# A change to a kernel

A Trainium2 kernel in Tile. Each change is traced through the code before it is run; then its result is given, and at the end why.

## The inputs

From the reference program:

~~~python
D_MODEL = 1024
BATCH = 1
SEQ = 1024
DEPTH = 2
GRID_W = 64
CTX_LEN = 256
HEAD_DIM = 64
CONV_W = 256
CONV_GROUPS = 4
CONV_K = 3
RET_HEADS = 6
RET_W = RET_HEADS * HEAD_DIM
NA_HEADS = 6
NA_W = NA_HEADS * HEAD_DIM
MIX_W = CONV_W + RET_W + NA_W
RET_CHUNK = 128
WIN_H = 8
WIN_W = 16
ROPE_BASE = 10000.0
LN_EPS = 1e-5
DEEPNORM_ALPHA = (2 * DEPTH) ** 0.25
DEEPNORM_BETA = (8 * DEPTH) ** -0.25
PROJ_SPLITS = (RET_W, RET_W, NA_W, NA_W,
               RET_W, RET_W, NA_W, NA_W,
               CONV_W, CONV_W, CONV_W, CONV_W)
PROJ_W = sum(PROJ_SPLITS)
KV_W = 2 * RET_W + 2 * NA_W
kernel_name = 'hybrid_conv_retention_natten_dit'
F32 = jnp.float32
_drawn_inputs = setup_inputs
def setup_inputs(seed: int = 0) -> dict:
    key = jax.random.key(seed)
    ks = jax.random.split(key, 14)
    nrm = jax.random.normal
    x = nrm(ks[0], (BATCH, SEQ, D_MODEL), F32)
    c = nrm(ks[1], (BATCH, D_MODEL), F32)
    ctx = nrm(ks[2], (BATCH, CTX_LEN, D_MODEL), F32)
    c_ctx = nrm(ks[3], (D_MODEL,), F32)
    w_mod = nrm(ks[4], (DEPTH, D_MODEL, 3 * D_MODEL), F32) * (0.5 * D_MODEL ** -0.5)
    b_mod = 0.01 * nrm(ks[5], (DEPTH, 3 * D_MODEL), F32)
    w_in = nrm(ks[6], (DEPTH, D_MODEL, PROJ_W), F32) * (D_MODEL ** -0.5)
    conv_w = nrm(ks[7], (DEPTH, CONV_K, CONV_W), F32) * (CONV_K ** -0.5)
    conv_b = 0.01 * nrm(ks[8], (DEPTH, CONV_W), F32)
    gamma = 1.0 - 2.0 ** (-5.0 - np.arange(RET_HEADS))
    decay_init = np.log(gamma / (1.0 - gamma)).astype(np.float32)
    ret_decay = jnp.asarray(decay_init)[None, None, :] + 0.1 * nrm(ks[9], (DEPTH, 2, RET_HEADS), F32)
    na_rpb = 0.05 * nrm(ks[10], (DEPTH, NA_HEADS, 2 * WIN_H - 1, 2 * WIN_W - 1), F32)
    w_out = nrm(ks[11], (DEPTH, MIX_W, D_MODEL), F32) * (DEEPNORM_BETA * MIX_W ** -0.5)
    ln_g = 1.0 + 0.01 * nrm(ks[12], (DEPTH, D_MODEL), F32)
    ln_b = 0.01 * nrm(ks[13], (DEPTH, D_MODEL), F32)
    return {'x': x, 'c': c, 'ctx': ctx, 'c_ctx': c_ctx, 'w_mod': w_mod, 'b_mod': b_mod,
            'w_in': w_in, 'conv_w': conv_w, 'conv_b': conv_b, 'ret_decay': ret_decay,
            'na_rpb': na_rpb, 'w_out': w_out, 'ln_g': ln_g, 'ln_b': ln_b}
def setup_inputs(seed=0):
    import zlib
    import numpy as np
    out = dict(_drawn_inputs(seed))
    spreads = {}
    factors = {'ctx': 4.059,
     'c_ctx': 3.09,
     'b_mod': 8.0,
     'conv_b': 59.599,
     'na_rpb': 200.0,
     'ln_g': 4.059,
     'ln_b': 3.871}
    for name, (base, spread) in spreads.items():
        noise = np.random.default_rng([zlib.crc32(name.encode()), seed]).standard_normal(out[name].shape)
        drawn = base * np.exp(spread * noise) if base else spread * noise
        out[name] = __import__('jax').numpy.asarray(drawn.astype(out[name].dtype))
    for name, factor in factors.items():
        out[name] = (out[name] * factor).astype(out[name].dtype)
    return out
~~~

## The kernel

This version passes the check below. Parts that the changes do not touch are left out, as marked.

~~~python
import math
from contextlib import ExitStack
import numpy as np
import concourse.bass as bass
import concourse.tile as tile
from concourse import mybir
from concourse._compat import with_exitstack
F = mybir.dt.float32
R = mybir.dt.float32r
AF = mybir.ActivationFunctionType
ALU = mybir.AluOpType
AX = mybir.AxisListType
PSUM = bass.MemoryType.PSUM
DRAM = bass.MemoryType.DRAM
DM, SEQ, CTX, DEPTH = 1024, 1024, 256, 2
TOK = SEQ + CTX
KC = DM // 128
HD = 64
ALPHA = (2 * DEPTH) ** 0.25
EPS = 1e-5
GRP = ((0, 512), (512, 512), (1024, 256))
C_RK, C_RV, C_NK, C_NV, C_RQ, C_RG, C_NQ, C_NG = [384 * i for i in range(8)]
C_CH, C_CB, C_CG, C_CZ = [3072 + 256 * i for i in range(4)]
Y_CONV, Y_RET, Y_NA = (0, 6), (1, 2, 3), (4, 5, 7)
W_OUT_ROWS = (0, 2, 3, 4, 5, 6, 1, 7)
NEG, LOW = -1.0e30, -3.0e38
RPB_W, RPB_LEN, RPB_RUN = 32, 992, 504
LAG = 2
def f32(ap):
    return ap.bitcast(F)
class Order:
    def __init__(self):
        self.t = 0.0
        self.side = []
        self.inside = False
    def start(self, gen):
        job = [gen, self.t]
        self.side.append(job)
        return job
    def step(self, job):
        self.inside = True
        try:
            wait = next(job[0])
            job[1] = self.t + wait
        except StopIteration:
            self.side.remove(job)
        self.inside = False
    def poll(self):
        if self.inside:
            return
        while True:
            due = [j for j in self.side if j[1] <= self.t]
            if not due:
                return
            self.step(due[0])
    def until(self, cond):
        while not cond():
            self.t = max(self.t, min(j[1] for j in self.side))
            self.poll()
    def finish(self, job):
        self.until(lambda: job not in self.side)
@with_exitstack
def backbone(ctx: ExitStack, tc: tile.TileContext, io):
    nc = tc.nc
    pe, act, dve, pool, sp = nc.tensor, nc.scalar, nc.vector, nc.gpsimd, nc.sync
    od = Order()
    def mm(out, lhsT, rhs, start, stop, cost):
        pe.matmul(out, lhsT, rhs, start=start, stop=stop)
        od.t += cost
        od.poll()
    const = ctx.enter_context(tc.tile_pool(name="const", bufs=1))
    wring = ctx.enter_context(tc.tile_pool(name="wring", bufs=5))
    hpool = ctx.enter_context(tc.tile_pool(name="hpool", bufs=1))
    psum = ctx.enter_context(tc.tile_pool(name="psum", bufs=1, space=PSUM))
    dram = ctx.enter_context(tc.tile_pool(name="dram", bufs=1, space=DRAM))
    def bank(tag, bufs):
        return psum.tile([128, 512], F, tag=tag, bufs=bufs, name=f"ps_{tag}")
# ... lines 78 to 81 left out
    def load_const(name, shape):
        t = const.tile(shape, F, name=f"c_{name}")
        sp.dma_start(t, io[name])
        return t
    cT = load_const("cT", [128, KC, 2])
    ident = None
    ones = const.tile([128, 128], F, name="c_ones")
    dve.memset(ones, 1.0)
    mhalf = const.tile([128, 8], F, name="mhalf")
    pool.memset(mhalf, -0.5)
    zero = const.tile([128, 1], F, name="zero")
    pool.memset(zero, 0.0)
    th = const.tile([128, KC, 2], F, name="c_th")
    act.activation(th, cT, AF.Tanh, scale=0.5)
    cs = const.tile([128, KC, 32], F, name="c_silu")
    dve.memset(cs, 0.0)
    c2 = const.tile([128, KC, 2], F, name="c_2silu")
    dve.scalar_tensor_tensor(c2, th, 1.0, cT, ALU.add, ALU.mult)
    dve.tensor_scalar(cs[:, :, 0:2], c2, 0.5, None, ALU.mult)
    def transpose(out, in_):
        pe.transpose(out, in_, ident[:in_.shape[0], :in_.shape[0]])
        od.t += 109
        od.poll()
    class Mod:
        def __init__(self, l):
            self.l = l
            self.bT = const.tile([128, 24], F, tag="bT", bufs=2, name="bT")
            sp.dma_start(self.bT, io["b_modT"][l])
            self.tab = const.tile([128, 24, 2], F, tag="mods", bufs=2, name="mods")
        def load(self, alloc, c0, w):
            out = []
            for hf in range(2):
                t = alloc()
                sp.dma_start(t, io["w_mod"][self.l, hf * 512:(hf + 1) * 512, c0:c0 + w]
                             .rearrange("(k p) c -> p k c", p=128))
                out.append(t)
            return out
        def product(self, dst, tiles, w, hf):
            for j in range(4):
                mm(dst[32 * j:32 * j + 32, :w], cs[:, 4 * hf + j, :], tiles[hf][:, j, :],
                   hf == 0, hf == 1, 80 * w // 128)
        def columns(self, ps, bank, parts):
            n = sum(k for _, k, _ in parts)
            m2 = const.tile([128, 512], F, tag="m2", name="m2")
# ... lines 126 to 130 left out
            for o, k, blk in parts:
                t = const.tile([128, 4, 2], F, tag="msum", bufs=2, name="msum")
# ... lines 133 to 136 left out
        def add_bias(self, t, k, blk):
            dve.scalar_tensor_tensor(
                self.tab[:, blk:blk + k, :], t, 1.0 if 8 <= blk < 16 else 0.0,
                self.bT[:, blk:blk + k].unsqueeze(2).to_broadcast([128, k, 2]),
                ALU.add, ALU.add)
        def background(self, blocks, tmp):
            def load(blk, kk):
                t = tmp.tile([128, 256], F, tag="wm", bufs=4, name="wm")
                sp.dma_start(t, io["w_mod"][self.l, kk * 128:(kk + 1) * 128,
                                            blk * 128:blk * 128 + 256])
                return t
# ... lines 148 to 150 left out
            for i, (blk, kk) in enumerate(todo):
# ... lines 152 to 154 left out
                if kk == 0:
                    acc = const.tile([128, 2, 256], F, tag="m2", name="acc")
# ... lines 157 to 163 left out
                if kk == KC - 1:
# ... lines 165 to 170 left out
                    m = const.tile([128, 2, 2], F, tag="msum", bufs=2, name="msum")
# ... lines 172 to 175 left out
    def split_lo(lo, raw, hi):
        flip[0] += 1
        eng = pool if flip[0] % 4 == 0 else dve
        eng.tensor_tensor(lo, raw, f32(hi), ALU.subtract)
    def wraw():
        return wring.tile([128, 512], F, tag="wr", bufs=3, name="wr")
    def split(raw, nm):
        hi = wring.tile([128, 512], R, tag="wh", name=nm + "h")
        lo = wring.tile([128, 512], R, tag="wl", name=nm + "l")
        act.copy(hi, raw)
        split_lo(lo, raw, hi)
        return hi, lo
    def w_cols(l, c0):
        t = [w_half(l, c0, hf) for hf in range(2)]
        return lambda kk, i: t[kk // 4][i][:, (kk % 4) * 128:(kk % 4 + 1) * 128]
    def w_half(l, c0, hf):
        raw = wraw()
        sp.dma_start(raw.rearrange("p (k c) -> p k c", c=128),
                     io["w_in"][l, hf * 512:(hf + 1) * 512, c0:c0 + 128]
                     .rearrange("(k p) c -> p k c", p=128))
        return split(raw, "w")
    def w_pair(l, ca, cb):
        t = []
        for q in range(4):
            raw = wraw()
            rr = raw.rearrange("p (k c) -> p k c", c=256)
            for j, c0 in enumerate((ca, cb)):
                sp.dma_start(rr[:, :, j * 128:(j + 1) * 128],
                             io["w_in"][l, q * 256:(q + 1) * 256, c0:c0 + 128]
                             .rearrange("(k p) c -> p k c", p=128))
            t.append(split(raw, "w"))
        return lambda kk, i: t[kk // 2][i][:, (kk % 2) * 256:(kk % 2 + 1) * 256]
    def new_h():
        return [[hpool.tile([128, KC, n], R, tag=f"h{j}{g}", name=f"h{j}{g}")
                 for j in range(2)] + [[]] for g, (o, n) in enumerate(GRP)]
    def ready(h, g):
        while h[g][2]:
            od.finish(h[g][2].pop())
    PASS = ((0, 0), (0, 1), (1, 0))
    def accumulate(ps, w, h, g, kks):
        n = GRP[g][1]
        ready(h, g)
        for kk in kks:
            for i, (a, b) in enumerate(PASS):
                mm(ps[:, :n], w(kk, a), h[g][b][:, kk, :], kk == 0 and i == 0,
                   kk == KC - 1 and i == 2, n / 2.37)
    def proj_T(l, c0, evac, h, groups):
        proj_Ts(l, ((c0, evac),), h, groups)
    def proj_Ts(l, units, h, groups):
        units = [(w_cols(l, c0), evac) for c0, evac in units]
        for g in groups:
            for w, evac in units:
                ps = pj()
                accumulate(ps, w, h, g, range(KC))
                evac(g, ps[:, :GRP[g][1]], GRP[g][1])
    def h_tile(h, mods, t, xz, tmp):
# ... lines 232 to 235 left out
        for hf in range(2):
# ... lines 237 to 247 left out
            act.copy(hi, ht)
            pool.tensor_tensor(lo, ht, f32(hi), ALU.subtract)
            yield 1000
    def decay_tables(l, tmp):
        x = tmp.tile([128, 12], F, tag="dk", bufs=8, name="dk")
        sp.dma_start(x, io["decay"][l:l + 1, :].to_broadcast([128, 12]))
        pos1 = tmp.tile([128, 128], F, tag="pos1", bufs=1, name="pos1")
        pos2 = tmp.tile([128, 128], F, tag="pos2", bufs=1, name="pos2")
        posq = tmp.tile([128, 128], F, tag="posq", bufs=1, name="posq")
        posk = tmp.tile([128, 2], F, tag="posk", bufs=1, name="posk")
        for t, nm in ((pos1, "pos1"), (pos2, "pos2"), (posq, "posq"), (posk, "posk")):
            sp.dma_start(t, io[nm])
        def new():
            return tmp.tile([128, 12], F, tag="dk", bufs=8, name="dk")
# ... lines 262 to 274 left out
        lg = const.tile([128, 12], F, tag="lg", name="lg")
        dve.scalar_tensor_tensor(lg, d, -2.0, ab, ALU.mult, ALU.add)
        lgs = const.tile([128, 6], F, tag="lgs", name="lgs")
        dve.tensor_copy(lgs[0:64], lg[0:64, 0:6])
        dve.tensor_copy(lgs[64:128], lg[64:128, 6:12])
        gc = const.tile([128, 2, 3], F, tag="gc", name="gc")
        lgh = lg.rearrange("p (f q h) -> p f q h", f=2, h=2)
        for hh in range(2):
            r = slice(64 * hh, 64 * hh + 64)
            act.activation(gc[r], lgh[r, :, :, hh], AF.Exp, scale=128.0)
        wka = tmp.tile([128, 6, 2], F, tag="wka", bufs=1, name="wka")
# ... lines 286 to 288 left out
        wk = const.tile([128, 6, 2], F, tag="wk", name="wk")
        act.activation(wk, wka, AF.Exp)
        D = tmp.tile([128, 6, 128], F, tag="D", bufs=1, name="D")
        Wq = tmp.tile([128, 6, 128], F, tag="Wq", bufs=1, name="Wq")
        for hh in range(6):
            tm = tmp.tile([128, 128], F, tag="dtmp", bufs=1, name="dtmp")
# ... lines 295 to 299 left out
    def gate_evac(t2, o_ap, y_block, yT, eng=None):
        def f(g, ps, n):
            o = GRP[g][0]
            t = t2("tanh")
            act.activation(t[:, :n], ps, AF.Tanh, scale=0.5)
            dve.scalar_tensor_tensor(t[:, :n], t[:, :n], 1.0, ps, ALU.add, ALU.mult)
            y = t2("ystage")
            (eng or pool).tensor_tensor(y[:, :n], t[:, :n], o_ap(g), ALU.mult)
            sp.dma_start(yT[y_block * 128:(y_block + 1) * 128, o:o + n], y[:, :n])
        return f
    def rope_evac(t2, rc, rs, dst, scale):
        def f(g, ps, n):
            o = GRP[g][0]
            if g == 2:
                act.activation(dst[:, o:o + n], ps, AF.Copy, scale=scale)
                return
            raw, sw = t2("rraw"), t2("rsw")
            act.activation(raw, ps, AF.Copy, scale=scale)
            dve.stream_shuffle(sw, raw, [(i + 16) % 32 for i in range(32)])
            pool.tensor_tensor(raw, raw, rc[:, o:o + n], ALU.mult)
            dve.tensor_tensor(sw, sw, rs[:, o:o + n], ALU.mult)
            dve.tensor_tensor(dst[:, o:o + n], raw, sw, ALU.add)
        return f
    def retention(l, h, yT, vn, ctx_q, begin):
        groups = (0, 1, 2)
        qgroups = groups if ctx_q else (0, 1)
        with ExitStack() as st:
            rp = st.enter_context(tc.tile_pool(name=f"ret{l}", bufs=2, reuse_waits="tile"))
            def t2(nm):
                return rp.tile([128, 512], F, tag="t2", bufs=7, name=nm)
            def proj_V(p, V):
                w = w_pair(l, C_RV + 128 * p, C_NV + 128 * p)
                for t in range(10):
# ... lines 333 to 336 left out
                    for kk in range(KC):
                        for i, (a, b) in enumerate(PASS):
                            mm(ps[:, :256], h[g][a][:, kk, off:off + 128], w(kk, b),
                               kk == 0 and i == 0, kk == KC - 1 and i == 2, 109)
                    sm = rp.tile([128, 2], F, tag="sm", bufs=4, name="sm")
# ... lines 342 to 348 left out
                    nv = rp.tile([128, 128], F, tag="nv", bufs=3, name="nv")
# ... lines 350 to 352 left out
                    else:
                        dst = vn[p][2 * t:2 * t + 1, :]
                        sp.dma_start(bass.AP(tensor=dst.tensor, offset=dst.offset,
                                             ap=[[128, 2], [16 * 128, 64], [1, 128]]), nv)
            def core(p, kT, qT, V, oT):
                ST = rp.tile([128, 10, 2, HD], F, tag="ST", bufs=1, name="ST")
                SS = rp.tile([128, 10, 128], F, tag="SS", bufs=1, name="SS")
                u = [ps_s(), ps_s(), ps_v()]
                def U(c):
                    return u[c // 4][:, c % 4 * 128:c % 4 * 128 + 128]
                def k_transposes(c0, nch):
# ... lines 364 to 368 left out
                    for j in range(nch):
                        c = c0 + j
                        kfb = rp.tile([128, 2, 2, HD], F, tag="kfb", bufs=5, name="kfb")
# ... lines 372 to 379 left out
                def updates(ks):
                    for c, kfb in ks:
                        for hh in range(2):
                            mm(U(c)[hh * 64:hh * 64 + 64], V[:, c, hh * HD:(hh + 1) * HD],
                               kfb[:, hh].rearrange("p f d -> p (f d)"), True, True, 141)
                def chains():
                    seqs = ([8, 9, 0, 1, 2, 3, 4, 5, 6, 7], [9, 8, 7, 6, 5, 4, 3, 2, 1, 0])
                    for fb in range(2):
                        dve.memset(ST[:, seqs[fb][0], fb], 0.0)
                    for i in range(9):
                        for fb in range(2):
                            a, b = seqs[fb][i:i + 2]
                            dve.scalar_tensor_tensor(
                                ST[:, b, fb], ST[:, a, fb], dec["gc"][:, fb, p:p + 1],
                                U(a)[:, fb * HD:(fb + 1) * HD], ALU.mult, ALU.add)
                def states(c0, n):
                    pt = ps_t()
                    for j in range(n):
                        transpose(pt[:, j * 128:(j + 1) * 128],
                                  ST[:, c0 + j].rearrange("p f d -> p (f d)"))
                    act.copy(SS[:, c0:c0 + n], pt[:, :n * 128].rearrange(
                        "p (c d) -> p c d", d=128))
# ... lines 402 to 410 left out
                def scores(g):
                    o, n = GRP[g]
                    nch = n // 128
                    qd = t2("qd")
                    dve.tensor_copy(qd[64:128, :n], qT[0:64, o:o + n])
                    dve.tensor_copy(qd[0:64, :n], qT[64:128, o:o + n])
                    res = []
                    banks = [ps_s(), ps_s()]
                    for j in range(nch):
                        cc = o + j * 128
                        for hh in range(2):
                            r0 = 64 * hh
                            mm(banks[hh][:, j * 128:(j + 1) * 128], kT[r0:r0 + 64, cc:cc + 128],
                               qT[r0:r0 + 64, cc:cc + 128], True, True, 218)
                    for hh in range(2):
                        sps = banks[hh]
                        s_sb = t2("ret_s")
                        dve.tensor_tensor(
                            s_sb[:, :n].rearrange("p (c i) -> p c i", i=128),
                            sps[:, :n].rearrange("p (c i) -> p c i", i=128),
                            dec["D"][:, 2 * p + hh, :].unsqueeze(1)
                            .to_broadcast([128, nch, 128]), ALU.mult)
                        qs = t2("ret_q")
                        for lo in (0, 64):
                            same = (lo == 0) == (hh == 0)
                            src = qT[lo:lo + 64, o:o + n] if same else qd[lo:lo + 64, :n]
                            (pool if lo else dve).tensor_tensor(
                                qs[lo:lo + 64, :n].rearrange("p (c i) -> p c i", i=128),
                                src.rearrange("p (c i) -> p c i", i=128),
                                dec["Wq"][lo:lo + 64, 2 * p + hh, :].unsqueeze(1)
                                .to_broadcast([64, nch, 128]), ALU.mult)
                        res.append((s_sb, qs))
                    return res
                def output(g, sq_in):
                    o, n = GRP[g]
                    ov = ps_v()
                    for j in range(n // 128):
                        c = o // 128 + j
                        for step in range(2):
                            for hh in range(2):
                                dst = ov[hh * 64:hh * 64 + 64, j * 128:(j + 1) * 128]
                                if step == 0:
                                    mm(dst, V[:, c, hh * HD:(hh + 1) * HD],
                                       sq_in[hh][0][:, j * 128:(j + 1) * 128], True, False, 141)
                                else:
                                    mm(dst, SS[:, c, hh * HD:(hh + 1) * HD],
                                       sq_in[hh][1][:, j * 128:(j + 1) * 128], False, True, 141)
                    act.copy(oT[:, o:o + n], ov[:, :n])
                    sq = t2("ret_sq")
                    act.activation(sq[:, :n], oT[:, o:o + n], AF.Square)
                    return sq
                def norm(g, sq):
                    o, n = GRP[g]
                    nch = n // 128
                    vps = ps_t()
                    np_ = 32 * nch
                    for j in range(nch):
                        mm(vps[32 * j:32 * j + 32, :128], selv, sq[:, j * 128:(j + 1) * 128],
                           True, True, 80)
                    ct = rp.tile([128, 128], F, tag="ct", bufs=1, name="ct")
                    dve.transpose(ct[:np_], vps[:np_, :128])
                    c8 = rp.tile([128, 4, 2], F, tag="c8", bufs=2, name="c8")
                    pool.tensor_scalar(
                        c8[:np_], ct[:np_].rearrange("p (b c) -> p b c", c=32)[:, :, 0:2],
                        1.0 / HD, EPS, ALU.mult, ALU.add)
                    r8 = rp.tile([128, 4, 2], F, tag="r8", bufs=2, name="r8")
                    pool.tensor_tensor(r8[:np_], c8[:np_], mhalf[:np_, 0:8].rearrange(
                        "p (b c) -> p b c", c=2), ALU.pow)
                    rr = rp.tile([128, 4, 2, 2], F, tag="rr", bufs=2, name="rr")
                    rh = rp.tile([128, 4, 2], R, tag="rh", bufs=2, name="rh")
                    dve.tensor_copy(rh[:np_], r8[:np_])
                    dve.tensor_copy(rr[:np_, :, 0, :], f32(rh[:np_]))
                    dve.tensor_tensor(rr[:np_, :, 1, :], r8[:np_], f32(rh[:np_]), ALU.subtract)
                    yield 6500
                    rt = ps_t()
                    transpose(rt[0:16, :np_], rr[:np_].rearrange("p b x h -> p (b x h)"))
                    r16 = rp.tile([16, 4, 128], R, tag="r16", bufs=1, name="r16")
                    dve.tensor_tensor(r16[:, :, :np_],
                                      rt[0:16, :np_].unsqueeze(1).to_broadcast([16, 4, np_]),
                                      mask16.unsqueeze(2).to_broadcast([16, 4, np_]), ALU.mult)
                    yield 2700
                    bc = ps_t()
                    mm(bc[:, :n].rearrange("p (b q) -> p b q", b=4), sel16,
                       r16[:, :, :np_], True, True, n / 2.37)
                    ov_v = oT[:, o:o + n].rearrange("p (g b t) -> p b g t", b=4, t=32)
                    dve.tensor_tensor(ov_v, ov_v,
# ... lines 497 to 500 left out
                for c0 in ((8,) if ctx_q else ()) + (0, 4):
                    states(c0, 2 if c0 == 8 else 4)
                    yield 1000
                for i, g in enumerate(order):
                    sq = output(g, sc)
                    yield 800
# ... lines 507 to 512 left out
            for p in range(3):
                tiles.append(dict(
                    kT=rp.tile([128, TOK], F, tag="kT", name="kT"),
                    qT=rp.tile([128, TOK], F, tag="qT", name="qT"),
                    V=rp.tile([128, 10, 128], F, tag="V", name="V"),
                    oT=rp.tile([128, TOK], F, tag="oT", bufs=3, name="oT")))
            rc = rp.tile([128, SEQ], F, tag="rc", bufs=1, name="rc")
            rs = rp.tile([128, SEQ], F, tag="rs", bufs=1, name="rs")
# ... lines 521 to 523 left out
            for p in range(3):
                T = tiles[p]
                k_ev = rope_evac(t2, rc, rs, T["kT"], HD ** -0.5)
                q_ev = rope_evac(t2, rc, rs, T["qT"], 1.0)
                if p == 0:
                    begin(k_ev, q_ev)
                    dec = decay_tables(l, rp)
                    proj_V(p, T["V"])
                else:
                    proj_T(l, C_RK + 128 * p, k_ev, h, groups)
                    proj_T(l, C_RQ + 128 * p, q_ev, h, qgroups)
                    proj_V(p, T["V"])
                if job is not None:
                    od.finish(job)
                job = od.start(core(p, T["kT"], T["qT"], T["V"], T["oT"]))
            for p in range(3):
                def normed(g):
                    od.until(lambda: (p, g) in done)
                    return tiles[p]["oT"][:, GRP[g][0]:GRP[g][0] + GRP[g][1]]
                proj_T(l, C_RG + 128 * p, gate_evac(t2, normed, Y_RET[p], yT),
                       h, (2, 0, 1) if ctx_q else (0, 1))
    def natten_conv(l, h, yT, vn, ctx_q, aside, w_out):
        qgroups = (2, 0, 1) if ctx_q else (0, 1)
        groups = (0, 1, 2) if ctx_q else (0, 1)
        segs = ((0, SEQ), (SEQ, TOK)) if ctx_q else ((0, SEQ),)
        with ExitStack() as st:
            gp = st.enter_context(tc.tile_pool(name=f"gate{l}", bufs=1, side="right",
                                               reuse_waits="tile"))
            np_cm = tc.tile_pool(name=f"na{l}", bufs=2, reuse_waits="tile")
            np_ = np_cm.__enter__()
            def flipped(t, o, rows):
                return bass.AP(tensor=t.tensor, offset=t[:, o:o + 1].offset,
                               ap=[list(t.ap[0]), [-8, rows], [8 * rows, 4], [-1, 8]])
            def t2(nm, dt=F):
                return gp.tile([128, 512], dt, tag="t2", bufs=4, name=nm)
            def k_evac(KS):
                def f(g, ps, n):
                    o = GRP[g][0]
                    for hh in range(2):
                        a, b = 64 * hh, 64 - 64 * hh
                        if g < 2:
                            src = ps.rearrange("p (r c) -> p c r", c=64)
                            hi, lo = (KS[x:x + 64, hh, 0:SEQ].rearrange(
                                "p (c r) -> p c r", r=16)[:, :, 8 * g:8 * g + 8] for x in (a, b))
                        else:
                            src = ps
                            hi, lo = (KS[x:x + 64, hh, o:o + n] for x in (a, b))
                        act.copy(hi, src[a:a + 64])
                        dve.tensor_tensor(lo, src[a:a + 64], f32(hi), ALU.subtract)
                return f
            def q_evac(QH, QL):
                def f(g, ps, n):
                    o = GRP[g][0]
                    qs = t2("qs")
                    if g < 2:
                        for x in range(2):
                            act.activation(flipped(qs, 256 * x + 63, 8),
                                           ps.rearrange("p (r x b c) -> p x r b c", x=2, b=4,
                                                        c=8)[:, x], AF.Copy, scale=HD ** -0.5)
                        src = qs.rearrange("p (k i) -> p k i", i=64)
                        sel = lambda t: t[:, 0:SEQ].rearrange(
                            "p (k i) -> p k i", i=128)[:, :, 64 - 64 * g:128 - 64 * g]
                    else:
                        act.activation(qs[:, :n], ps, AF.Copy, scale=HD ** -0.5)
                        src = qs[:, :n]
                        sel = lambda t: t[:, o:o + n]
                    for hh in range(2):
                        a, b = 64 * hh, 64 - 64 * hh
                        dve.tensor_copy(sel(QH[a:a + 64, hh]), src[a:a + 64])
                        act.copy(sel(QH[b:b + 64, hh]), src[a:a + 64])
                        dve.tensor_tensor(sel(QL[a:a + 64]), src[a:a + 64],
                                          f32(sel(QH[a:a + 64, hh])), ALU.subtract)
                return f
            def scores(dst, QH, QL, KS, hh, qo, ko, n):
                a = 64 * hh
                mm(dst, QH[:, hh, qo:qo + 128], KS[:, hh, ko:ko + n], True, False, n / 2.35)
                mm(dst, QL[a:a + 64, qo:qo + 128], KS[a:a + 64, hh, ko:ko + n], False, True,
                   n / 2.35)
            def col(nm):
                return np_.tile([128, 1], F, tag=nm, bufs=3, name=nm)
            def normalize(P, n, s):
                r = col("rc1")
                dve.reciprocal(r, s)
                dve.tensor_scalar(P[:, :n], P[:, :n], r, 0.5, ALU.mult, ALU.mult)
            def window(k):
                return max(k - 1, 0), 3 if 0 < k < 7 else 2
            def core(p, QH, QL, KS, oN):
                VA = np_.tile([128, 10, 128], F, tag="VA", bufs=1, name="VA")
                sp.dma_start(VA, vn[p].rearrange("(a p) d -> p a d", p=128))
                bias = []
                for hh in range(2):
                    E = t2("E")
                    rp = io["rpb"][l, 2 * p + hh]
                    sp.dma_start(E[:, :RPB_RUN], bass.AP(
                        tensor=rp.tensor, offset=rp.offset,
                        ap=[[RPB_W, 16], [1, 8], [1, RPB_RUN]]))
                    tabs = []
                    for o, nc_ in ((8, 16), (0, 24), (0, 16)):
                        B = np_.tile([128, nc_, 16], F, tag=f"B{len(tabs)}", name="B")
                        pool.tensor_tensor(
                            B, bass.AP(tensor=E.tensor, offset=E[:, o:o + 1].offset,
                                       ap=[list(E.ap[0]), [1, nc_], [RPB_W, 16]]),
                            rmask.unsqueeze(1).to_broadcast([128, nc_, 16]), ALU.add)
                        if nc_ == 24:
                            pool.tensor_tensor(B, B, cmask.unsqueeze(2)
                                               .to_broadcast([128, 24, 16]), ALU.add)
                        tabs.append(B.rearrange("p c r -> p (c r)"))
                    bias.append(tabs)
                def s_ctx(i):
                    t, hh = i // 2, i % 2
                    sc = ps_s()
                    scores(sc[:, :256], QH, QL, KS, hh, SEQ + t * 128, SEQ, 256)
                    nm = col("nm")
                    dve.tensor_reduce(nm, sc[:, :256], AX.X, ALU.max)
                    dve.tensor_scalar(nm, nm, -1.0, None, ALU.mult)
                    P = np_.tile([128, 640], F, tag="P", bufs=LAG + 2, name="P")
                    s1 = col("sa")
                    act.activation(P[:, :256], sc[:, :256], AF.Exp, bias=nm, accum_out=s1)
                    normalize(P, 256, s1)
                    return P
                def s_lat(i):
                    k, hh = i // 2, i % 2
                    k0, nt = window(k)
                    n = 128 * nt
                    B = bias[hh][(k > 0) + (k == 7)]
                    sc, sl = ps_s(), ps_s()
                    scores(sc[:, :256], QH, QL, KS, hh, k * 128, SEQ, 256)
                    scores(sl[:, :n], QH, QL, KS, hh, k * 128, k0 * 128, n)
                    m0, mx, nm = col("m0"), col("mx"), col("nm")
                    P = np_.tile([128, 640], F, tag="P", bufs=LAG + 2, name="P")
                    dve.tensor_tensor_reduce(
                        P[:, :256], sc[:, :256], zero.to_broadcast([128, 256]), 1.0, LOW,
                        ALU.add, ALU.max, m0)
                    dve.tensor_tensor_reduce(
                        P[:, 256:256 + n], sl[:, :n], B, 1.0, m0, ALU.add, ALU.max, mx)
                    dve.tensor_scalar(nm, mx, -1.0, None, ALU.mult)
                    s = col("sa")
                    act.activation(P[:, :256 + n], P[:, :256 + n], AF.Exp, bias=nm, accum_out=s)
                    normalize(P, 256 + n, s)
                    return P
                def turn(P, nt):
                    PT = np_.tile([128, 640], F, tag="PT", bufs=4, name="PT")
                    pt = ps_t()
                    for i in range(min(nt, 4)):
                        transpose(pt[:, i * 128:(i + 1) * 128], P[:, i * 128:(i + 1) * 128])
                    n = min(nt, 4) * 128
                    act.copy(PT[:, :n], pt[:, :n])
                    if nt > 4:
                        pt = ps_t()
                        transpose(pt[:, :128], P[:, 512:640])
                        dve.tensor_copy(PT[:, 512:640], pt[:, :128])
                    return PT
                def pv(ov, vals, PTs):
                    for i, v in enumerate(vals):
                        for hh in range(2):
                            mm(ov[hh * 64:hh * 64 + 64], v[:, hh * HD:(hh + 1) * HD],
                               PTs[hh][:, i * 128:(i + 1) * 128], i == 0, i == len(vals) - 1, 141)
                items = ([("c", i) for i in range(4)] if ctx_q else []) + \
                    [("l", i) for i in range(16)]
                Ps, PTs, ov = {}, {}, None
                yield 3000
                n = len(items)
                for step in range(n + LAG + 3):
                    if step < n:
                        kind, i = items[step]
                        Ps[kind, i] = s_lat(i) if kind == "l" else s_ctx(i)
                        if step == n - 1:
                            passed.add(("scores", p))
                    back = step - LAG - 2
                    if 0 <= back < n and items[back][1] % 2 == 1:
                        kind, i = items[back]
                        k = i // 2
                        pair = [PTs.pop((kind, i - 1)), PTs.pop((kind, i))]
                        vals = [VA[:, a, :] for a in (8, 9)]
                        if kind == "l":
                            k0, nt = window(k)
                            vals += [VA[:, a, :] for a in range(k0, k0 + nt)]
                        c = k % 4
                        if c == 0:
                            ov = ps_v()
                        pv(ov[:, c * 128:(c + 1) * 128], vals, pair)
                        if kind == "c" and k == 1:
                            act.copy(oN[:, SEQ:TOK], ov[:, :256])
                        elif kind == "l" and c == 3:
                            act.copy(oN[:, 0:SEQ].rearrange(
                                "p (r x b c) -> p x r b c", x=2, b=4, c=8)[:, k // 4],
                                flipped(ov, 127, 16))
                    back = step - LAG
                    if 0 <= back < n:
                        kind, i = items[back]
                        PTs[kind, i] = turn(Ps.pop((kind, i)), 2 + window(i // 2)[1] if kind == "l" else 2)
                    yield (1800 if p < 2 else 1500) if step < n else 800
            cw = const.tile([128, 2, 3], F, tag="cw", name="cw")
            cbias = const.tile([128, 2], F, tag="cbias", name="cbias")
            sp.dma_start(cw, io["conv_w"][l])
            sp.dma_start(cbias, io["conv_b"][l])
            def conv(b):
                u = gp.tile([128, TOK], F, tag="u", name="u")
                t = gp.tile([128, TOK], F, tag="cv", name="cv")
                def ev_cg(g, ps, n):
                    act.copy(u[:, GRP[g][0]:GRP[g][0] + n], ps)
                def ev_ch(g, ps, n):
                    v = u[:, GRP[g][0]:GRP[g][0] + n]
                    dve.tensor_tensor(v, v, ps, ALU.mult)
                def ev_cb(g, ps, n):
                    v = t[:, GRP[g][0]:GRP[g][0] + n]
                    dve.scalar_tensor_tensor(v, ps, 0.5, v, ALU.mult, ALU.mult)
                proj_T(l, C_CG + 128 * b, ev_cg, h, groups)
                yield
                proj_T(l, C_CH + 128 * b, ev_ch, h, groups)
                for a, e in segs:
                    dve.tensor_scalar(t[:, a:e], u[:, a:e], cw[:, b, 1:2], cbias[:, b:b + 1],
                                      ALU.mult, ALU.add)
                    dve.scalar_tensor_tensor(t[:, a + 1:e], u[:, a:e - 1], cw[:, b, 0:1],
                                             t[:, a + 1:e], ALU.mult, ALU.add)
                    dve.scalar_tensor_tensor(t[:, a:e - 1], u[:, a + 1:e], cw[:, b, 2:3],
                                             t[:, a:e - 1], ALU.mult, ALU.add)
                yield
                proj_T(l, C_CB + 128 * b, ev_cb, h, groups)
                yield
                z = (C_CZ + 128 * b, gate_evac(
                    t2, lambda g: t[:, GRP[g][0]:GRP[g][0] + GRP[g][1]], Y_CONV[b], yT,
                    dve if b else None))
                if b == 0:
                    proj_T(l, *z, h, groups)
                else:
                    proj_Ts(l, (gate(2), z), h, groups)
                yield
            def conv_units():
                for b in range(2):
                    yield from conv(b)
            cu = conv_units()
            KSs = [np_.tile([128, 2, TOK], R, tag="KS", name="KS") for _ in range(3)]
            state = {}
            def keys(p):
                proj_T(l, C_NK + 128 * p, k_evac(KSs[p]), h, (0, 1, 2))
            def queries(p):
                QH = np_.tile([128, 2, TOK], R, tag="QH", bufs=1, name="QH")
                QL = np_.tile([128, TOK], R, tag="QL", bufs=1, name="QL")
                proj_T(l, C_NQ + 128 * p, q_evac(QH, QL), h, qgroups)
                return QH, QL
            def begin(p, Q):
                oN = gp.tile([128, TOK], F, tag="oN", name="oN")
                state[p] = oN
                def run():
                    yield from core(p, *Q, KSs[p], oN)
                    passed.add(("out", p))
                    if p == 2:
                        np_cm.__exit__(None, None, None)
                        while side in od.side:
                            yield 500
                        yield from w_out()
                return od.start(run())
            def gate(p):
                def values(g):
                    od.until(lambda: ("out", p) in passed)
                    return state[p][:, GRP[g][0]:GRP[g][0] + GRP[g][1]]
                return C_NG + 128 * p, gate_evac(t2, values, Y_NA[p], yT, dve if p == 2 else None)
            passed = set()
            side = od.start(aside(gp))
            keys(0)
            job = begin(0, queries(0))
            for p in (1, 2):
                next(cu)
                next(cu)
                keys(p)
                od.until(lambda: ("scores", p - 1) in passed)
                Q = queries(p)
                proj_T(l, *gate(p - 1), h, groups)
                job = begin(p, Q)
            next(cu)
            next(cu)
            next(cu)
            next(cu)
            od.finish(job)
    mod = Mod(0)
    h = new_h()
    x1 = dram.tile([SEQ, DM], F, name="x1")
    spool_cm = tc.tile_pool(name="start", bufs=1, reuse_waits="tile")
    spool = spool_cm.__enter__()
    xs = [spool.tile([128, n // 128, DM], F, name=f"x{g}") for g, (o, n) in enumerate(GRP)]
    STAGES = ((0,), (1, 2), (3, 4), (5, 6), (7,))
    def stage_load(kks):
        w = 128 * len(kks)
        al = lambda: spool.tile([128, 4, 256], F, tag="wm0", bufs=8, name="wm0")[:, :, :w]
        tiles = [mod.load(al, c0 + 128 * kks[0], w) for c0 in (0, 1024)]
        return tiles
    def stage_x(kks):
        cols = slice(kks[0] * 128, kks[-1] * 128 + 128)
        for g, (o, n) in enumerate(GRP):
            src = (io["ctx"] if g == 2 else io["x"][o:o + n])[:, cols]
            sp.dma_start(xs[g][:, :, cols], src.rearrange("(j p) c -> p j c", p=128))
    have = set()
    def stage(kks, tiles):
        nk = len(kks)
        yield 0 if kks[0] == 0 else 2500
        ps = ps_v()
        for i in range(2):
            for hf in range(2):
                mod.product(ps[:, 128 * nk * i:128 * nk * (i + 1)], tiles[i], 128 * nk, hf)
        yield from mod.columns(ps[:, :256 * nk], ps_v,
                               ((0, nk, kks[0]), (nk, nk, 8 + kks[0])))
        for g, (o, n) in enumerate(GRP):
            v = 1 if g == 2 else 0
            for kk in kks:
                pt = ps_t()
                for j in range(n // 128):
                    transpose(pt[:, j * 128:(j + 1) * 128],
                              xs[g][:, j, kk * 128:(kk + 1) * 128])
                ht = spool.tile([128, 512], F, tag="ht", bufs=3, name="ht")
                dve.tensor_scalar(ht[:, :n], pt[:, :n], mod.tab[:, 8 + kk, v:v + 1],
                                  mod.tab[:, kk, v:v + 1], ALU.mult, ALU.add)
                act.copy(h[g][0][:, kk, :], ht[:, :n])
                (pool if kk % 2 else dve).tensor_tensor(
                    h[g][1][:, kk, :], ht[:, :n], f32(h[g][0][:, kk, :]), ALU.subtract)
                have.add((g, kk))
# ... lines 840 to 843 left out
    def first_w(u):
        return lambda kk, i: wts[u][kk // 4][i][:, (kk % 4) * 128:(kk % 4 + 1) * 128]
    def small():
        nonlocal ident
        ident = load_const("ident", [128, 128])
    def begin_stage(i):
        kks = STAGES[i]
        tiles = stage_load(kks)
        if i == 0:
            small()
        stage_x(kks)
        if 0 in kks or 4 in kks:
            for u, c0 in enumerate((C_RK, C_RQ)):
                wts[u].append(w_half(0, c0, kks[-1] // 4))
        return od.start(stage(kks, tiles))
    begin_stage(0)
    for i, kks in enumerate(STAGES):
        if i + 1 < len(STAGES):
            begin_stage(i + 1)
        if i == 1:
# ... lines 864 to 866 left out
            sel16 = const.tile([16, 128], R, name="sel16r")
# ... lines 868 to 876 left out
    def first(k_ev, q_ev):
        for g, (o, n) in enumerate(GRP):
            k_ev(g, acc_k[g][:, :n], n)
            if g < 2:
                q_ev(g, acc_q[g][:, :n], n)
        ps = pj()
        accumulate(ps, first_w(1), h, 2, range(KC))
        q_ev(2, ps[:, :CTX], CTX)
    def early(l, h):
        wk, wq = w_cols(l, C_RK), w_cols(l, C_RQ)
        todo = [(wk, 0, pj()), (wq, 0, pj()), (wk, 1, pj()), (wq, 1, ps_s())]
        for w, g, ps in todo:
            accumulate(ps, w, h, g, range(KC))
        def begin(k_ev, q_ev):
            for (w, g, ps), ev in zip(todo, (k_ev, q_ev) * 2):
                ev(g, ps[:, :512], 512)
            ps = pj()
            accumulate(ps, wk, h, 2, range(KC))
            k_ev(2, ps[:, :CTX], CTX)
        return begin
    for l in range(DEPTH):
        last = l == DEPTH - 1
        yT = dram.tile([DM, TOK], F, name=f"yT{l}")
        vn = [dram.tile([TOK, 128], F, name=f"vn{l}{p}") for p in range(3)]
        mod_l = mod
        mod_n = None if last else Mod(l + 1)
        def aside(tmp):
            yield from mod_l.background(range(16, 24, 2), tmp)
            if mod_n is not None:
                yield from mod_n.background(range(0, 16, 2), tmp)
        retention(l, h, yT, vn, not last, first)
        with ExitStack() as st:
            wo, held, op, job = [], [], None, None
            def gate_rows(v, held):
                for hf in range(2):
                    ps = ps_s()
                    dg = const.tile([128, 512], F, tag="m2", name="dg")
                    dve.tensor_tensor(
                        dg.rearrange("p (j c) -> p j c", c=128),
                        ident.unsqueeze(1).to_broadcast([128, 4, 128]),
                        mod_l.tab[:, 16 + 4 * hf:20 + 4 * hf, v:v + 1]
                        .to_broadcast([128, 4, 128]), ALU.mult)
                    yield 3000
                    mm(ps, ones, dg, True, True, 866)
                    held.append(ps)
            def gate_copy(held):
                gt = op.tile([128, DM], F, tag="gt", name="gt")
                for hf, ps in enumerate(held):
                    act.copy(gt[:, hf * 512:(hf + 1) * 512], ps)
                return gt
            def w_out():
                nonlocal op, job
                op = st.enter_context(tc.tile_pool(name=f"wo{l}", bufs=1, reuse_waits="tile"))
                wo.extend([op.tile([128, KC, 512], R, name=f"wo{i}{j}") for j in range(2)]
# ... lines 931 to 942 left out
            lp = st.enter_context(tc.tile_pool(name=f"ln{l}", bufs=2, side="right",
                                               reuse_waits="tile"))
            lng = lp.tile([128, DM], F, bufs=1, name="lng")
            lnb = lp.tile([128, DM], F, bufs=1, name="lnb")
            sp.dma_start(lng, io["ln_g"][l:l + 1, :].to_broadcast([128, DM]))
            sp.dma_start(lnb, io["ln_b"][l:l + 1, :].to_broadcast([128, DM]))
            def lt2(nm):
                return lp.tile([128, 512], F, tag="t2", name=nm)
            def load_y(t):
                ys = []
                for hf in range(2):
                    raw = wraw()
                    sp.dma_start(raw.rearrange("p (k t) -> p k t", t=128),
                                 yT[hf * 512:(hf + 1) * 512, t * 128:(t + 1) * 128]
                                 .rearrange("(k p) t -> p k t", p=128))
                    ys.append(split(raw, "y"))
                return ys
# ... lines 960 to 962 left out
            for t in range(8 if last else 10):
# ... lines 964 to 970 left out
                z = lp.tile([128, DM], F, tag="z", name="z")
                if l == 0:
                    src = (io["x"][t * 128:(t + 1) * 128] if t < 8
                           else io["ctx"][(t - 8) * 128:(t - 7) * 128])
                else:
                    src = x1[t * 128:(t + 1) * 128, :]
                sp.dma_start(z, src)
                w = 256 if last and t == 7 else 512
                stats = lp.tile([128, DM // w, 6], F, tag=f"st{w}", name="st")
                for c in range(DM // w):
                    hf, o = c * w // 512, c * w % 512
                    ps = pj()
                    for kk in range(KC):
                        yy = ys[kk // 4]
                        for i, (a, b) in enumerate(PASS):
                            mm(ps[:, :w], yy[a][:, (kk % 4) * 128:(kk % 4 + 1) * 128],
                               wo[hf][b][:, kk, o:o + w], kk == 0 and i == 0,
                               kk == KC - 1 and i == 2, w / 2.37)
# ... lines 989 to 993 left out
                mv = lp.tile([128, 2], F, tag="mv", name="mv")
                dve.bn_aggr(mv, stats)
                rstd = lp.tile([128, 1], F, tag="rstd", name="rstd")
                pool.tensor_scalar(rstd, mv[:, 1:2], EPS, 1.0, ALU.add, ALU.mult)
                pool.tensor_tensor(rstd, rstd, mhalf[:, 0:1], ALU.pow)
                for c in range(0, DM, 512):
                    cols = slice(c, c + 512)
# ... lines 1001 to 1018 left out
def _constants():
# ... lines 1020 to 1046 left out
    sign = np.tile(np.concatenate([-np.ones(nf, f), np.ones(nf, f)]), 2)
# ... lines 1048 to 1059 left out
def kernel(**inputs):
# ... lines 1061 to 1083 left out
    arrays = {k: np.ascontiguousarray(v) for k, v in arrays.items()}
    nc = _bacc.Bacc("TRN2", target_bir_lowering=False, num_devices=1)
    io = {
        k: nc.dram_tensor(f"in_{k}", v.shape, _mybir.dt.from_np(v.dtype),
# ... lines 1088 to 1090 left out
    io["out"] = nc.dram_tensor("out_0", (SEQ, DM), _mybir.dt.float32,
# ... lines 1092 to 1097 left out
~~~

## The check

Each version is built for the chip and then run in the instruction-level simulator with its race detector on. The run must end, and the outputs must be finite and agree with the reference within bounds. A version can fail by a data race, a semaphore race, a deadlock, NaN or inf, wrong values, a read of memory that it has not written, or a refusal by the build. The simulator fills memory that was never written with NaN and refuses most reads of bytes that still belong to an earlier tile. Tile gives a tile its slot at its first write; tiles of one tag take their slots in the order in which the code first writes them, while other ready work may be reordered; a deadlock over slots is found when the kernel is built.

## Change 1, to the kernel above

~~~diff
--- before.py
+++ after.py
@@ -591,14 +591,12 @@
                         a, b = 64 * hh, 64 - 64 * hh
                         dve.tensor_copy(sel(QH[a:a + 64, hh]), src[a:a + 64])
                         act.copy(sel(QH[b:b + 64, hh]), src[a:a + 64])
-                        dve.tensor_tensor(sel(QL[a:a + 64]), src[a:a + 64],
+                        dve.tensor_tensor(sel(QL[a:a + 64, hh]), src[a:a + 64],
                                           f32(sel(QH[a:a + 64, hh])), ALU.subtract)
                 return f
             def scores(dst, QH, QL, KS, hh, qo, ko, n):
-                a = 64 * hh
-                mm(dst, QH[:, hh, qo:qo + 128], KS[:, hh, ko:ko + n], True, False, n / 2.35)
-                mm(dst, QL[a:a + 64, qo:qo + 128], KS[a:a + 64, hh, ko:ko + n], False, True,
-                   n / 2.35)
+                for i, Q in enumerate((QH, QL)):
+                    mm(dst, Q[:, hh, qo:qo + 128], KS[:, hh, ko:ko + n], i == 0, i == 1, n / 2.2)
             def col(nm):
                 return np_.tile([128, 1], F, tag=nm, bufs=3, name=nm)
             def normalize(P, n, s):
@@ -753,13 +751,15 @@
                 for b in range(2):
                     yield from conv(b)
             cu = conv_units()
+            QL = np_.tile([128, 2, TOK], R, tag="QL", bufs=1, name="QL")
+            for hh in range(2):
+                pool.memset(f32(QL[64 - 64 * hh:128 - 64 * hh, hh]), 0.0)
             KSs = [np_.tile([128, 2, TOK], R, tag="KS", name="KS") for _ in range(3)]
             state = {}
             def keys(p):
                 proj_T(l, C_NK + 128 * p, k_evac(KSs[p]), h, (0, 1, 2))
             def queries(p):
                 QH = np_.tile([128, 2, TOK], R, tag="QH", bufs=1, name="QH")
-                QL = np_.tile([128, TOK], R, tag="QL", bufs=1, name="QL")
                 proj_T(l, C_NQ + 128 * p, q_evac(QH, QL), h, qgroups)
                 return QH, QL
             def begin(p, Q):
~~~

### Trace

1. The diff, hunk by hunk.
 - `q_evac`: the low part now goes to `QL[a:a + 64, hh]` instead of `QL[a:a + 64]`.
 - `scores`: the second product becomes a full 128-row matmul, `QL[:, hh, ...]` against `KS[:, hh, ...]`.
 - Allocation: `QL` goes from `[128, TOK]` per `queries(p)` to one `[128, 2, TOK]` per layer, tag `QL`, `bufs=1`, pool `np_`. Two Pool memsets zero half of it.

2. Low-part write. `QL[a:a+64, hh]` is a 64 by 1280 view, so `sel` applies as it did. Inputs `src[a:a+64]` and `QH[a:a+64, hh]` both start at partition `a`, so their quadrants agree. This closes.

3. Are all 128 rows of `QL[:, hh]` written before the read? For hh=0 the evacuation writes rows 0-63 and the memset range is `64 - 0:128 - 0`, rows 64-127. For hh=1 the evacuation writes 64-127 and the memset 0-63. The memset covers all 1280 columns. Columns 1024-1279 of the evacuated half are written only for g == 2; `s_ctx`, their only reader, runs only under `ctx_q`, when `qgroups` has 2. This closes.

4. Product. `KS` holds the high key in half `a` and the low key in half `b`. The first matmul gives qh·kh + qh·kl; the new one gives ql·kh + 0·kl. `keys` runs groups (0, 1, 2), so the other operand is finite and written. The accumulation flags stay True/False, then False/True, over the same bank region. The values are unchanged.

5. Does one `QL` for three head pairs lose data? `queries(1)` follows `od.until(lambda: ("scores", 0) in passed)`, which is set after the last `s_lat`. The matmuls of pair 0 are therefore traced before the overwrite, and Tile orders the write after those reads. The zero halves are never overwritten. `np_` is closed only after core 2. No race or slot cycle shows.

6. Memset legality: Pool writing SBUF through an fp32 view is an ordinary memory operation. The Trainium skill does not say whether a float32r operand may be produced through that view; no fault is concluded from it.

7. Space. One partition of `QL` grows from 1280·4 = 5120 to 10240 bytes. Does that fit? Pool `np_`, default `bufs=2`:
 - `KS` 2·10240 = 20480; `QH` 10240; `QL` 10240; `VA` 5120.
 - B0, B1, B2: 2·(1024 + 1536 + 1024) = 7168.
 - `P` 4·2560 = 10240; `PT` 4·2560 = 10240.
 - Five column tags (rc1, nm, sa, m0, mx) with 3 buffers, padded to 32 bytes: 480.
 - Sum 74208.

8. Pools live at the same time.
 - `gp`: `t2` 4·2048 = 8192; `u`, `cv`, `oN` 3·5120 = 15360; `wm` 4·1024 = 4096. Sum 27648.
 - `hpool`: two parts of 8·1280·4 = 40960 each, 81920.
 - `wring`: `wr` 3·2048, `wh` 5·2048, `wl` 5·2048, sum 26624.
 - With `np_`: 74208 + 27648 + 81920 + 26624 = 210400.

9. Printed tiles of `const`, without padding: cT 64, ones 512, mhalf 32, zero 4, th 64, cs 1024, c2 64, bT 192, mods 384, m2 2048, msum 64, ident 512, sel16 512, lg 48, lgs 24, gc 24, wk 48, cw 24, cbias 8: 5652. Total at least 216052.

10. The limit: the Trainium skill's SBUF page gives 224 KiB active less 16 KiB of descriptor scratch, about 208 KiB = 212992 bytes. The construction `_bacc.Bacc("TRN2", target_bir_lowering=False, num_devices=1)` shows no option that gives the scratch back. The new total is over by at least 3060 bytes. Left-out constants such as selv, mask16, rmask and cmask only add.

11. Does the count agree with the passing code? There it is 216052 - 5120 = 210932, leaving 2060 bytes for padding and the unseen constants. That fits, so the count contradicts nothing. The retention phase gives a second check: its printed large tiles come to about 96256, plus 108544 for `hpool` and `wring` and the constants, just below the same limit. Both phases appear to be packed up to 208 KiB.

12. Could lifetimes relieve it? `side="right"` places `gp` at the other end but takes the same bytes. `np_` and `gp` are open together, and `hpool`, `wring` and `const` last for the kernel. `wo` opens only after `np_cm.__exit__`, so it is not counted. Nothing is freed to pay for the 5120 bytes.

13. Weighing. Arithmetic, coverage and ordering hold. The one fault is the SBUF total, met at allocation before anything runs and on every schedule. The forecast is a refusal for lack of space; the remaining doubt is whether the builder's usable limit is really 208 KiB.

Verdict before the run: the build refuses it (chance of passing: 13 in 100).

### Result

The version was refused by the build.

~~~text
ValueError: Not enough space for pool "na0" with 72.46875 kb per partition, max_allocated=0 in MemoryType.SB. There was 68.40625 kb per partition left
  Pool allocated at kernel.py:553
  line 1094, in kernel: backbone(tc, io)
~~~

## Trying a fix

Steps 7 to 10 found it: 72.46875 kb is step 7's 74208 bytes for `na0`, against 70048 left, 4160 over. The repair must free that much in `np_`; `P` and `PT` each need only three live 2560-byte buffers, so one each goes.

~~~diff
--- before.py
+++ after.py
@@ -635,5 +635,5 @@
                     dve.tensor_reduce(nm, sc[:, :256], AX.X, ALU.max)
                     dve.tensor_scalar(nm, nm, -1.0, None, ALU.mult)
-                    P = np_.tile([128, 640], F, tag="P", bufs=LAG + 2, name="P")
+                    P = np_.tile([128, 640], F, tag="P", bufs=LAG + 1, name="P")
                     s1 = col("sa")
                     act.activation(P[:, :256], sc[:, :256], AF.Exp, bias=nm, accum_out=s1)
@@ -649,5 +649,5 @@
                     scores(sl[:, :n], QH, QL, KS, hh, k * 128, k0 * 128, n)
                     m0, mx, nm = col("m0"), col("mx"), col("nm")
-                    P = np_.tile([128, 640], F, tag="P", bufs=LAG + 2, name="P")
+                    P = np_.tile([128, 640], F, tag="P", bufs=LAG + 1, name="P")
                     dve.tensor_tensor_reduce(
                         P[:, :256], sc[:, :256], zero.to_broadcast([128, 256]), 1.0, LOW,
@@ -661,5 +661,5 @@
                     return P
                 def turn(P, nt):
-                    PT = np_.tile([128, 640], F, tag="PT", bufs=4, name="PT")
+                    PT = np_.tile([128, 640], F, tag="PT", bufs=3, name="PT")
                     pt = ps_t()
                     for i in range(min(nt, 4)):
~~~

The pool falls by 5120 bytes to 69088, its size before the change, under 70048. At step s, P(s) reuses P(s-3), turned at step s-1. PT(s-2) reuses PT(s-5), whose item, when three tiles are live, is odd and was consumed by `pv` at step s-1. No slot cycle follows. The risk is a second fault: the memset through `f32` may be refused as producer of a float32r matmul operand. Chance of passing: 72 in 100.

The patched version passed the check.

The run confirms that the pool fits with three `P` and three `PT` buffers, without a slot deadlock, and that the memset through `f32` is accepted; it was not run on a chip. It cures the fault for the check and keeps the wide `QL` and the full-row product. It gives up one buffer of slack in each tag, so a new `P` or `PT` waits for the last use of the tile three before it, where it was four before it. Neither reduction was tested alone; each frees 2560 bytes, less than the 4160 that were missing. The text before the run was too strict in saying that the bytes must be freed in `np_`: bytes freed in another pool open at the same time would also have counted.

## Why change 1 failed

The deciding rule, that a pool must fit the bytes left per partition, comes from the message. Before the change the same pool took 69088 bytes, because `QL` was `[128, TOK]`; that left 960 bytes to spare. The second head's half of `QL` costs 5120 bytes per partition, more than that margin.

On a chip. The build refuses this version, so no program exists and nothing reaches a chip.

The trace in hindsight. Step 7 decided it: its sum for `np_` is exactly the message's figure. Steps 8 to 10 recount to 216052 against 212992, over by 3060 as a lower bound; the message gives 4160, so 1100 bytes of padding and left-out constants likely account for the difference if the limit is 212992. Step 11's 2060 spare bytes become 960 by the same 1100. The result agrees with the 208 KiB limit that step 13 doubted, although the message prints only what was left for the pool. Step 6's open point, the memset through an fp32 view, is answered for the build and simulator by the patched version, which keeps it.

To carry over. When a change widens or adds a tile or raises a `bufs`, multiply the padded bytes per partition of each tag's largest tile by its `bufs`, add the pools open at the same time, and compare the total with the bytes usable per partition.
